# A change to a kernel

A Trainium2 kernel in Tile for eight cores. Each change is traced through the code before it is run; then its result is given, and at the end why.

## The inputs

From the reference program:

~~~python
D_MODEL = 1024
BATCH = 1
SEQ = 512
DEPTH = 1
HEAD_DIM = 64
N_HEADS = D_MODEL // HEAD_DIM
ML_HEADS = N_HEADS // 4
FOX_HEADS = (N_HEADS - ML_HEADS) // 2
MOBA_HEADS = N_HEADS - ML_HEADS - FOX_HEADS
FOX_W = FOX_HEADS * HEAD_DIM
ML_W = ML_HEADS * HEAD_DIM
MOBA_W = MOBA_HEADS * HEAD_DIM
Q_BLOCK = 128
ML_CHUNK = 64
ML_CONV = 4
MOBA_BLOCK = 256
MOBA_TOPK = 3
ALIBI_MAX = 8.0
D_FF = ((8 * D_MODEL // 3 + 255) // 256) * 256
EPS = 1e-6
SPLIT_SIZES = (FOX_W, FOX_W, FOX_W, FOX_HEADS,
               ML_W, ML_W, ML_W, ML_HEADS, ML_HEADS, ML_W,
               MOBA_W, MOBA_W, MOBA_W)
IN_COLS = sum(SPLIT_SIZES)
kernel_name = 'hybrid_fox_mlstm_moba_block'
_drawn_inputs = setup_float32
def setup_float32(seed: int = 0) -> dict:
    key = jax.random.key(0)
    ks = jax.random.split(key, 22)
    n = jax.random.normal
    f32 = jnp.float32
    return {
        'x': n(ks[0], (BATCH, SEQ, D_MODEL), f32),
        'c': n(ks[1], (BATCH, D_MODEL), f32),
        'w_ada': n(ks[2], (DEPTH, D_MODEL, 6 * D_MODEL), f32) * (0.5 * D_MODEL ** -0.5),
        'b_ada': n(ks[3], (DEPTH, 6 * D_MODEL), f32) * 0.01,
        'norm1_g': 1.0 + 0.02 * n(ks[4], (DEPTH, D_MODEL), f32),
        'norm2_g': 1.0 + 0.02 * n(ks[5], (DEPTH, D_MODEL), f32),
        'w_in': n(ks[6], (DEPTH, D_MODEL, IN_COLS), f32) * D_MODEL ** -0.5,
        'fox_f_bias': 2.0 + 0.1 * n(ks[7], (DEPTH, FOX_HEADS), f32),
        'fox_q_g': 1.0 + 0.02 * n(ks[8], (DEPTH, HEAD_DIM), f32),
        'fox_k_g': 1.0 + 0.02 * n(ks[9], (DEPTH, HEAD_DIM), f32),
        'ml_conv_w': n(ks[10], (DEPTH, ML_CONV, 2 * ML_W), f32) * ML_CONV ** -0.5,
        'ml_conv_b': 0.01 * n(ks[11], (DEPTH, 2 * ML_W), f32),
        'ml_i_bias': 0.1 * n(ks[12], (DEPTH, ML_HEADS), f32),
        'ml_f_bias': 3.0 + 0.1 * n(ks[13], (DEPTH, ML_HEADS), f32),
        'ml_h_g': 1.0 + 0.02 * n(ks[14], (DEPTH, ML_W), f32),
        'moba_q_g': 1.0 + 0.02 * n(ks[15], (DEPTH, HEAD_DIM), f32),
        'moba_k_g': 1.0 + 0.02 * n(ks[16], (DEPTH, HEAD_DIM), f32),
        'w_out': n(ks[17], (DEPTH, D_MODEL, D_MODEL), f32) * D_MODEL ** -0.5,
        'w_gate_up': n(ks[18], (DEPTH, D_MODEL, 2 * D_FF), f32) * D_MODEL ** -0.5,
        'w_down': n(ks[19], (DEPTH, D_FF, D_MODEL), f32) * D_FF ** -0.5,
    }
def setup_float32(seed=0):
    import zlib
    import numpy as np
    out = dict(_drawn_inputs(seed))
    spreads = {}
    factors = {'b_ada': 5.728,
     'norm1_g': 8.0,
     'norm2_g': 8.0,
     'fox_f_bias': 8.0,
     'fox_q_g': 8.0,
     'fox_k_g': 8.0,
     'ml_conv_b': 64.0,
     'ml_i_bias': 64.0,
     'ml_f_bias': 8.0,
     'ml_h_g': 51.671,
     'moba_q_g': 8.0,
     'moba_k_g': 8.0}
    for name, (base, spread) in spreads.items():
        noise = np.random.default_rng([zlib.crc32(name.encode()), seed]).standard_normal(out[name].shape)
        drawn = base * np.exp(spread * noise) if base else spread * noise
        out[name] = __import__('jax').numpy.asarray(drawn.astype(out[name].dtype))
    for name, factor in factors.items():
        out[name] = (out[name] * factor).astype(out[name].dtype)
    return out
def setup_inputs():
    return {k: jnp.asarray(v).astype(jnp.bfloat16) for k, v in setup_float32(0).items()}
~~~

## The kernel

This version passes the check below. Parts that the changes do not touch are left out, as marked.

~~~python
import numpy as np
import ml_dtypes
from concourse import mybir
import concourse.bass as bass
BF = mybir.dt.bfloat16
F = mybir.dt.float32
H = mybir.dt.float16
A = mybir.AluOpType
ACT = mybir.ActivationFunctionType
X = mybir.AxisListType.X
EN = mybir.EngineType
G = [list(range(8))]
CORES = ("core_a", "core_b", "hbm")
EPS = 1e-6
NEG = -1e30
def input_shard_spec():
    return {
        "w_ada": (None, CORES, None),
        "c": (None, CORES),
        "x": (None, CORES, None),
    }
def _const_tables():
# ... lines 23 to 41 left out
def kernel(tc, ins, outs):
    nc = tc.nc
    out = outs[0]
    pe, ve, ac, po, sp = nc.tensor, nc.vector, nc.scalar, nc.gpsimd, nc.sync
# ... lines 46 to 52 left out
    def gate(d, on):
        tc.add_manual_dep(d.ins, on.ins.name, sync_dep, reason="load held behind an exchange")
    def exchange(*sends):
        with tc.collective(replica_groups=G, shared_outs=[o for _, o, _ in sends], sems=len(sends)) as cc:
            incs = []
            for sem, (kind, o, i) in zip(cc.sems, sends):
                pat = {"repeat": "R p f -> S p R f"} if kind == "gather" else {"rearrange": "R p S f -> S p R f"}
                incs.append(cc.remote_dma_broadcast_einops(o, i, remote_sem=sem, **pat))
            for sem, inc, (_, o, _) in zip(cc.sems, incs, sends):
                cc.wait_inc(sem, inc, acquire=[o])
    with tc.sbuf_pool(name="sb", bufs=1) as sb, tc.psum_pool(name="ps", bufs=1) as pp, \
            tc.manual_schedule(engines={EN.PE, EN.DVE, EN.Activation, EN.Pool, EN.SP}):
        def bank(i, shape, dt, name):
            return pp.tile(shape, dt, tag=f"b{i}", name=name)
        def T(shape, dt, name):
            return sb.tile(shape, dt, name=name)
# ... lines 69 to 76 left out
        ac.dma_start(out=xo[64:128, :], in_=ins["x"][0][:, 512:1024])
# ... lines 78 to 89 left out
        wq = T([128, 8, 512], BF, "wq")
        wg = T([128, 8, 6], BF, "wg")
# ... lines 92 to 96 left out
        ct = T([128, 10], F, "ct")
# ... lines 98 to 115 left out
        ve.memset(zf[:], 0.0)
        def warm(n, bk, name):
            wb = bank(bk, [128, 512], F, name)
            for _ in range(n):
                pe.matmul(wb[:], wrm[:, 0:128], wrm[:], start=True, stop=True)
        junk = T([128, 512], BF, "junk")
        ss = T([128, 1], F, "ss")
        ac.activation(out=junk[:], in_=xo[:], func=ACT.Square, accum_out=ss[:])
        small = bank(7, [128, 512], F, "small0")
        pe.matmul(small[:, 0:1], pair_f[:], ss[:], start=True, stop=True)
        sce = T([128, 1], F, "sce")
        ac.activation(out=sce[:], in_=ccol[:], func=ACT.Exp, scale=-1.0)
        rr = T([128, 1], F, "rr")
        ac.activation(out=rr[:], in_=small[:, 0:1], func=ACT.Ln, scale=1.0 / 1024, bias=epsc[:])
        ac.activation(out=rr[:], in_=rr[:], func=ACT.Exp, scale=-0.5)
        sc1p = T([128, 1], F, "sc1p")
        ve.tensor_scalar(out=sc1p[:], in0=sce[:], scalar1=1.0, scalar2=None, op0=A.add)
        scr = T([128, 1], F, "scr")
        ve.reciprocal(out=scr[:], in_=sc1p[:])
        sct = T([128, 1], BF, "sct")
        ve.tensor_tensor(out=sct[:], in0=ccol[:], in1=scr[:], op=A.mult)
        ident_h = T([128, 128], H, "ident_h")
        ve.tensor_copy(out=ident_h[:], in_=ident)
        xn = T([128, 512], H, "xn")
        ve.tensor_scalar(out=xn[:], in0=xo[:], scalar1=rr[:], scalar2=None, op0=A.mult)
        xT = bank(1, [128, 4, 128], H, "xT")
        for j in range(4):
            pe.transpose(xT[:, j, :], xn[:, j * 128:(j + 1) * 128], ident_h[:])
        ms1 = T([128, 16], F, "ms1")
        for j in range(16):
            pe.matmul(small[:, 16 + j:17 + j], wada[:, j * 128:(j + 1) * 128], sct[:], start=True, stop=True)
        xs = T([128, 4, 128], H, "xs")
        ve.tensor_copy(out=xs[:, 0:2, :], in_=xT[:, 0:2, :])
        ve.tensor_copy(out=ms1[:], in_=small[:, 16:32])
        last_xs = ve.tensor_copy(out=xs[:, 2:4, :], in_=xT[:, 2:4, :])
        vps = bank(2, [128, 64], BF, "vps")
        pe.transpose(vps[:], rows[:], ident[0:64, 0:64])
        vecs = T([128, 64], F, "vecs")
        ve.tensor_copy(out=vecs[:], in_=vps[:])
        warm(8, 0, "wrm0")
        mg1 = T([128, 8, 16], F, "mg1")
        xg = T([128, 2, 8, 256], H, "xg")
        exchange(("gather", mg1[:], ms1[:]), *(("gather", xg[:, a], xs[:, 2 * a:2 * a + 2, :].rearrange("p j t -> p (j t)")) for a in range(2)))
        gate(sp.dma_start(out=wq[:, :, 128:256], in_=w_in[:, :, bass.ds(k_off, 128)]), last_xs)
        cf = T([128, 384], F, "cf")
        sp.dma_start(out=cf[:], in_=f_t[:, :])
        sp.dma_start(out=wq[:, :, 256:384], in_=w_in[:, :, bass.ds(v_off, 128)])
        gains = T([64, 4], BF, "gains")
        for n, nm in enumerate(("fox_q_g", "fox_k_g", "moba_q_g", "moba_k_g")):
            sp.dma_start(out=gains[:, n:n + 1], in_=ins[nm].rearrange("o k -> k o"))
        cvw = T([128, 2, 4], BF, "cvw")
        cvb = T([128, 2], BF, "cvb")
        for t in range(2):
            sp.dma_start(out=cvw[:, t, :], in_=ins["ml_conv_w"][0].rearrange("j c -> c j")[bass.ds(pm2 * 128 + t * 256, 128), :])
            sp.dma_start(out=cvb[:, t:t + 1], in_=ins["ml_conv_b"].rearrange("o k -> k o")[bass.ds(pm2 * 128 + t * 256, 128), :])
        sp.dma_start(out=wq[:, :, 384:512], in_=w_in[:, :, bass.ds(o_off, 128)])
        hg = T([128, 128], BF, "hg")
        sp.dma_start(out=hg[:], in_=ins["ml_h_g"][0:1, bass.ds(pm2 * 128, 128)].to_broadcast([128, 128]))
# ... lines 174 to 177 left out
        chunk_row = [0, 128, 256, 640, 768, 896, 384, 512]
        for ch in range(8):
            sp.dma_start(out=wo[:, ch, :], in_=w_out[chunk_row[ch]:chunk_row[ch] + 128, :])
        KA = ((0, 4, 1, 5), (2, 6, 3, 7))
        KO = KA[0] + KA[1]
# ... lines 183 to 185 left out
        def load_gu(n):
            return sp.dma_start(out=wgu[:, KO[n]], in_=wgu_d[KO[n]][:, :, bass.ds(gu_off, 352)])
        for n in range(4):
            load_gu(n)
        wd = T([128, 3, 8, 1024], BF, "wd")
        w_down = ins["w_down"][0].rearrange("(r q) n -> q r n", r=8)
        MT = ((0, 128), (128, 128), (256, 96))
        wd_list = [(j, r) for j in range(3) for r in range(8)]
        def load_wd(n):
            j, r = wd_list[n]
            q0, qn = MT[j]
            return sp.dma_start(out=wd[0:qn, j, r, :], in_=w_down[q0:q0 + qn, r, :])
        ident_f = cf[:, 0:128]
        tri_f = cf[:, 128:256]
        mask_t = cf[:, 256:384]
        qk = T([128, 4, 2, 2, 67], H, "qk")
        rawp = T([128, 2, 515], BF, "rawp")
        vaug = T([128, 4, 2, 66], BF, "vaug")
        kg = T([128, 1], F, "kg")
        mr1 = T([128, 16], F, "mr1")
        mod1 = T([128, 16], F, "mod1")
        a1 = T([128, 8], F, "a1")
        hnT = T([128, 8, 512], H, "hnT")
        NWARM = (5, 5)
        ve.memset(qk[:, :, 0, :, 64:65], 0.0)
        ve.memset(qk[:, :, 0, :, 65:67], 1.0)
        ve.memset(qk[:, :, 1, :, 64:65], 1.0)
        ve.memset(rawp[:, :, 0:3], 0.0)
        ve.memset(vaug[:, :, :, 64:65], 1.0)
        ve.memset(kg[:], 1.0)
        def front(arm):
            warm(NWARM[arm], 0, f"wrmb{arm}")
            ve.tensor_reduce(out=mr1[:], in_=mg1[:].rearrange("p r f -> p f r"), op=A.add, axis=X)
            ve.tensor_tensor(out=mod1[:], in0=mr1[:], in1=vecs[:, 0:16], op=A.add)
            ve.scalar_tensor_tensor(out=a1[:], in0=mod1[:, 8:16], scalar=1.0, in1=vecs[:, 48:56], op0=A.add, op1=A.mult)
            for a in range(2):
                for n, ch in enumerate(KA[a]):
                    o_ = hnT[:, ch, :].rearrange("p (r t) -> p r t", r=8)
                    i_ = xg[:, a, :, n * 64:(n + 1) * 64]
                    if n < 3:
                        ve.tensor_scalar(out=o_, in0=i_, scalar1=a1[:, ch:ch + 1], scalar2=mod1[:, ch:ch + 1], op0=A.mult, op1=A.add)
                    else:
                        ac.activation(out=o_, in_=i_, func=ACT.Identity, scale=a1[:, ch:ch + 1], bias=mod1[:, ch:ch + 1])
        yT = T([128, 512], BF, "yT")
        yn = T([128, 4, 128], BF, "yn")
        ms2 = T([128, 32], F, "ms2")
        def gates(small):
            for tb in range(4):
                for n, kk in enumerate(KO):
                    pe.matmul(small[:, tb * 6:tb * 6 + 6], hnT[:, kk, tb * 128:(tb + 1) * 128], wg[:, kk, :], start=(n == 0), stop=(n == 7))
            return small[:, 0:24].rearrange("p (a b) -> p a b", a=4)
        def mod2_partial(small):
            for j in range(32):
                pe.matmul(small[:, 64 + j:65 + j], wada[:, (16 + j) * 128:(17 + j) * 128], sct[:], start=True, stop=True)
        class LogSig:
            def __init__(self, T, fx, pre):
                self.mn = T([128, 4, 2], F, pre + "mn")
                ve.tensor_scalar(out=self.mn[:], in0=fx[:], scalar1=0.0, scalar2=None, op0=A.min)
                na = T([128, 4, 2], F, pre + "na")
                ve.scalar_tensor_tensor(out=na[:], in0=self.mn[:], scalar=2.0, in1=fx[:], op0=A.mult, op1=A.subtract)
                ex = T([128, 4, 2], F, pre + "ex")
                ac.activation(out=ex[:], in_=na[:], func=ACT.Exp)
                self.l1 = T([128, 4, 2], F, pre + "l1")
                ac.activation(out=self.l1[:], in_=ex[:], func=ACT.Ln, bias=1.0)
                self.lf = T([128, 4, 2], F, pre + "lf")
                self.pf = T([128, 3, 2], F, pre + "pf")
            def prefix(self):
                lf, pf = self.lf, self.pf
                ve.tensor_tensor(out=lf[:], in0=self.mn[:], in1=self.l1[:], op=A.subtract)
                ve.tensor_copy(out=pf[:, 0, :], in_=lf[:, 0, :])
                ve.tensor_tensor(out=pf[:, 1, :], in0=lf[:, 0, :], in1=lf[:, 1, :], op=A.add)
                ve.tensor_tensor(out=pf[:, 2, :], in0=pf[:, 1, :], in1=lf[:, 2, :], op=A.add)
            def cumsum(self, small):
                cum = small[:, 32:40].rearrange("p (a b) -> p a b", a=4)
                pe.matmul(cum, tri_f, self.lf[:], start=True, stop=False)
                pe.matmul(cum[:, 1:4, :], ones_f[:], self.pf[:], start=False, stop=True)
                return cum
        with tc.If(pid > 5, preferred_fallthrough_block=True), tc.sbuf_pool(name="sm", bufs=1, reuse_waits="tile") as sa:
            def TA(shape, dt, name):
                return sa.tile(shape, dt, name=name)
            front(1)
            small = bank(7, [128, 512], F, "small2")
            fg = gates(small)
            fx = TA([128, 4, 2], F, "mfx")
            ve.tensor_tensor(out=fx[:], in0=fg[:, :, 4:6], in1=gb[:, 2:4].unsqueeze(1).to_broadcast([128, 4, 2]), op=A.add)
            ls = LogSig(TA, fx, "m")
            ac.preload_act_table_set("exp_and_others")
            ix = TA([128, 4, 2], F, "mix")
            ve.tensor_tensor(out=ix[:], in0=fg[:, :, 0:2], in1=gb[:, 4:6].unsqueeze(1).to_broadcast([128, 4, 2]), op=A.add)
            ls.prefix()
            def raw_proj(t):
                raw = bank(t, [128, 512], F, f"raw{t}")
                for n, kk in enumerate(KO):
                    pe.matmul(raw[:], wq[:, kk, t * 128:(t + 1) * 128], hnT[:, kk, :], start=(n == 0), stop=(n == 7))
                if t == 0:
                    ve.tensor_copy(out=rawp[:, t, 3:515], in_=raw[:])
                else:
                    ac.copy(out=rawp[:, t, 3:515], in_=raw[:])
            raw_proj(0)
            cum = ls.cumsum(small)
            Fc = TA([128, 4, 2], F, "Fc")
            ve.tensor_copy(out=Fc[:], in_=cum)
            u = TA([128, 4, 2], F, "u")
            ve.tensor_tensor(out=u[:], in0=ix[:], in1=Fc[:], op=A.subtract)
            u16 = TA([128, 2, 2, 4], H, "u16")
            u16f = TA([128, 2, 4], F, "u16f")
            ve.tensor_scalar(out=u16f[:], in0=u[:].rearrange("p t h -> p h t"), scalar1=1.0 / 16, scalar2=None, op0=A.mult)
            ve.tensor_copy(out=u16[:, 0], in_=u16f[:])
            ve.tensor_tensor(out=u16[:, 1], in0=u16f[:], in1=u16[:, 0], op=A.subtract)
            ident16 = TA([128, 128], H, "ident16")
            ve.tensor_scalar(out=ident16[:], in0=ident, scalar1=16.0, scalar2=None, op0=A.mult)
            cvwf = TA([128, 10], F, "cvwf")
            ve.tensor_copy(out=cvwf[:, 0:8], in_=cvw[:].rearrange("p t j -> p (t j)"))
            ve.tensor_copy(out=cvwf[:, 8:10], in_=cvb[:])
            cdg = TA([128, 10, 128], BF, "cdg")
            one_b = TA([128, 1], BF, "one_b")
            ve.memset(one_b[:], 1.0)
            cln = TA([128, 2], F, "cln")
            ve.memset(cln[:, 0:1], float(np.log(EPS)))
            ve.memset(cln[:, 1:2], 1e-36)
            for j in range(10):
                ve.tensor_scalar(out=cdg[:, j, :], in0=ident, scalar1=cvwf[:, j:j + 1], scalar2=None, op0=A.mult)
            raw_proj(1)
            Mb = [TA([128, 512], F, f"Mb{h}") for h in range(2)]
            Md = [TA([128, 4, 128], F, f"Md{h}") for h in range(2)]
            Um = [TA([128, 4, 128], F, f"Um{h}") for h in range(2)]
            for h in range(2):
                po.tensor_tensor(out=Um[h][:], in0=mask_t.unsqueeze(1).to_broadcast([128, 4, 128]), in1=u[:, :, h:h + 1].to_broadcast([128, 4, 128]), op=A.subtract)
            def running_max(h):
                ub = bank(5 + h, [128, 512], F, f"ub{h}")
                for tb in range(4):
                    for part in range(2):
                        pe.matmul(ub[:, tb * 128:(tb + 1) * 128], u16[:, part, h, tb:tb + 1].to_broadcast([128, 128]), ident16[:], start=(part == 0), stop=(part == 1))
                ve.tensor_tensor_scan(out=Mb[h][:], data0=ub[:], data1=zf[:].to_broadcast([128, 512]), initial=0.0, op0=A.max, op1=A.max)
                po.tensor_tensor(out=Md[h][:], in0=Mb[h][:].rearrange("p (a b) -> p a b", a=4), in1=Um[h][:], op=A.add)
            cvs = []
            cth = []
            qkb = []
            def conv(t):
                cv = bank(2 + t, [128, 512], F, f"cv{t}")
                for j in range(4):
                    pe.matmul(cv[:], cdg[:, t * 4 + j, :], rawp[:, t, j:j + 512], start=(j == 0), stop=False)
                pe.matmul(cv[:], cdg[:, 8 + t, :], one_b[:].to_broadcast([128, 512]), start=False, stop=True)
                cvs.append(cv)
            def conv_tanh(t):
                th_ = TA([128, 512], F, f"cth{t}")
                ac.activation(out=th_[:], in_=cvs[t][:], func=ACT.Tanh, scale=0.5)
                cth.append(th_)
            def conv_silu(t):
                qb_ = TA([128, 512], BF, f"mq{t}")
                ve.scalar_tensor_tensor(out=qb_[:], in0=cth[t][:], scalar=1.0, in1=cvs[t][:], op0=A.add, op1=A.mult)
                qkb.append(qb_)
            D = [TA([128, 4, 512], H, f"D{h}") for h in range(2)]
            Dd = [TA([128, 4, 128], H, f"Dd{h}") for h in range(2)]
            PT = [TA([128, 4, 512], BF, f"mPT{h}") for h in range(2)]
# ... lines 341 to 347 left out
            def vo(tb):
                ps = bank((4, 0, 6, 4)[tb], [128, 256], F, f"vo{tb}")
                for n, kk in enumerate(KO):
                    pe.matmul(ps[:], hnT[:, kk, tb * 128:(tb + 1) * 128], wq[:, kk, 256:512], start=(n == 0), stop=(n == 7))
                return ps
            def vo_out(tb, ps):
                ac.copy(out=vaug[:, tb, :, 0:64], in_=ps[:, 0:128].rearrange("p (h d) -> p h d", h=2))
                ac.activation(out=th[:, tb, :], in_=ps[:, 128:256], func=ACT.Tanh, scale=0.5)
            def decay_off(h):
                for sbk in range(3):
                    ac.activation(out=D[h][:, sbk, (sbk + 1) * 128:512], in_=Mb[h][:, (sbk + 1) * 128:512], func=ACT.Exp, scale=-1.0, bias=u[:, sbk, h:h + 1])
            def decay_diag(h):
                ac.activation(out=Dd[h][:], in_=Md[h][:], func=ACT.Exp, scale=-1.0)
            def scores(h, sbk, bk):
                s = bank(bk, [128, 512], F, f"ms{sbk}{h}")
                pe.matmul(s[:, sbk * 128:512], qkb[1][h * 64:(h + 1) * 64, sbk * 128:(sbk + 1) * 128], qkb[0][h * 64:(h + 1) * 64, sbk * 128:512], start=True, stop=True)
                if sbk < 3:
                    ve.scalar_tensor_tensor(out=PT[h][:, sbk, (sbk + 1) * 128:512], in0=s[:, (sbk + 1) * 128:512], scalar=0.125 / 4, in1=D[h][:, sbk, (sbk + 1) * 128:512], op0=A.mult, op1=A.mult)
                ve.scalar_tensor_tensor(out=PT[h][:, sbk, sbk * 128:(sbk + 1) * 128], in0=s[:, sbk * 128:(sbk + 1) * 128], scalar=0.125 / 4, in1=Dd[h][:, sbk, :], op0=A.mult, op1=A.mult)
# ... lines 367 to 388 left out
            v3 = vo(3)
            for tb, ps in ((1, v1), (2, v2), (3, v3)):
                vo_out(tb, ps)
            ac.preload_act_table_set("natural_log_exp_and_others")
            hps = [bank((0, 1)[h], [128, 4, 66], F, f"mhps{h}") for h in range(2)]
            def weigh(h):
                for jb in range(4):
                    for sbk in range(jb + 1):
                        pe.matmul(hps[h][:, jb, 0:65], PT[h][:, sbk, jb * 128:(jb + 1) * 128], vaug[:, sbk, h, 0:65], start=(sbk == 0), stop=(sbk == jb))
                ac.activation(out=hsq[:, :, h, :], in_=hps[h][:, :, 0:65], func=ACT.Square)
            weigh(0)
            weigh(1)
            mod2_partial(small)
            ms_ = TA([128, 4, 2], F, "msum")
            Mn = TA([128, 4, 2], F, "Mn")
            for h in range(2):
                ve.tensor_reduce(out=Mn[:, :, h], in_=Um[h][:], op=A.add, axis=X)
            ve.tensor_tensor(out=ms_[:], in0=Mn[:], in1=Fc[:], op=A.add)
            em2 = TA([128, 4, 2], F, "em2")
            ac.activation(out=em2[:], in_=ms_[:], func=ACT.Exp, scale=-2.0, bias=cln[:, 0:1])
            ve.scalar_tensor_tensor(out=go[:], in0=th[:], scalar=1.0, in1=hg[:].unsqueeze(1).to_broadcast([128, 4, 128]), op0=A.add, op1=A.mult)
            for h in range(2):
                ve.tensor_reduce(out=hss[:, :, h], in_=hsq[:, :, h, 0:64], op=A.add, axis=X)
            ve.scalar_tensor_tensor(out=zz[:], in0=hsq[:, :, :, 64], scalar=EPS, in1=em2[:], op0=A.mult, op1=A.max)
            ve.scalar_tensor_tensor(out=zz[:], in0=hss[:], scalar=1.0 / 64, in1=zz[:], op0=A.mult, op1=A.add)
            ac.activation(out=rz[:], in_=zz[:], func=ACT.Ln, bias=cln[:, 1:2])
            ac.activation(out=rz[:], in_=rz[:], func=ACT.Exp, scale=-0.5)
            for h in range(2):
                ve.scalar_tensor_tensor(out=hgo[:, :, h, :], in0=hps[h][:, :, 0:64], scalar=0.5, in1=go[:, :, h * 64:(h + 1) * 64], op0=A.mult, op1=A.mult)
            for a in range(2):
                aa = slice(2 * a, 2 * a + 2)
                ve.tensor_tensor(out=yn[:, aa].rearrange("p t (h d) -> p t h d", h=2), in0=hgo[:, aa], in1=rz[:, aa].unsqueeze(3).to_broadcast([128, 2, 2, 64]), op=A.mult)
            ac.copy(out=ms2[:], in_=small[:, 64:96])
        with tc.If(pid < 6, preferred_fallthrough_block=True), tc.sbuf_pool(name="sa", bufs=1, reuse_waits="tile") as sa:
            def TA(shape, dt, name):
                return sa.tile(shape, dt, name=name)
            front(0)
            small = bank(7, [128, 512], F, "small1")
            fg = gates(small)
            fx = TA([128, 4, 2], F, "fx")
            ve.tensor_tensor(out=fx[:], in0=fg[:, :, 0:2], in1=gb[:, 0:2].unsqueeze(1).to_broadcast([128, 4, 2]), op=A.add)
            ls = LogSig(TA, fx, "s")
            gp = TA([64, 2], F, "gp")
            ve.tensor_tensor(out=gp[:, 0:1], in0=gains[:, 0:1], in1=gains[:, 1:2], op=A.mult)
            ve.tensor_tensor(out=gp[:, 1:2], in0=gains[:, 2:3], in1=gains[:, 3:4], op=A.mult)
            gd = TA([64, 1], F, "gd")
            ve.tensor_tensor(out=gd[:], in0=gp[:, 0:1], in1=gp[:, 1:2], op=A.subtract)
            gs = TA([64, 1], F, "gs")
            ve.scalar_tensor_tensor(out=gs[:], in0=gd[:], scalar=ct[0:64, 0:1], in1=gp[:, 1:2], op0=A.mult, op1=A.add)
            ve.tensor_scalar(out=kg[0:64, :], in0=gs[:], scalar1=0.125 / 16, scalar2=None, op0=A.mult)
            sq = TA([128, 4, 256], F, "sq")
            ssq = TA([128, 4, 4], F, "ssq")
            lq = TA([128, 4, 4], F, "lq")
            rq = TA([128, 4, 4], F, "rq")
            qkT = [bank(2 + h, [128, 2, 512], H, f"qkT{h}") for h in range(2)]
            qks_all = TA([128, 2, 2, 512], H, "qks")
            qks = [qks_all[:, h] for h in range(2)]
            ips = {}
            ips = {}
            def in_proj(tb):
                ps = ips[tb] = bank((0, 1, 4, 5)[tb], [128, 256], F, f"ips{tb}")
                for n, kk in enumerate(KO):
                    pe.matmul(ps[:], hnT[:, kk, tb * 128:(tb + 1) * 128], wq[:, kk, 0:256], start=(n == 0), stop=(n == 7))
            def stats(tb):
                ps = ips[tb]
                ac.activation(out=sq[:, tb, :], in_=ps[:, 0:256], func=ACT.Square)
                ve.tensor_reduce(out=ssq[:, tb, :], in_=sq[:, tb, :].rearrange("p (g d) -> p g d", g=4), op=A.add, axis=X)
                ac.activation(out=lq[:, tb, :], in_=ssq[:, tb, :], func=ACT.Ln, scale=1.0 / 64, bias=epsc[:])
                ac.activation(out=rq[:, tb, :], in_=lq[:, tb, :], func=ACT.Exp, scale=-0.5)
            vps_ = []
            def v_proj(tb):
                if not vps_:
                    vps_.append(bank(6, [128, 4, 128], F, "vproj"))
                for n, kk in enumerate(KO):
                    pe.matmul(vps_[0][:, tb, :], hnT[:, kk, tb * 128:(tb + 1) * 128], wq[:, kk, 256:384], start=(n == 0), stop=(n == 7))
            def scale_qk(tb):
                ve.tensor_tensor(out=qk[:, tb].rearrange("p t h d -> p (t h) d")[:, :, 0:64], in0=ips[tb][:, 0:256].rearrange("p (g d) -> p g d", g=4), in1=rq[:, tb, :].unsqueeze(2).to_broadcast([128, 4, 64]), op=A.mult)
            def trans(tb):
                for h in range(2):
                    for t in range(2):
                        pe.transpose(qkT[h][0:67, t, tb * 128:(tb + 1) * 128], qk[:, tb, t, h, :], ident_h[:])
            def evac(a):
                for h in range(2):
                    ac.copy(out=qks[h][0:67, 0, a * 256:(a + 1) * 256], in_=qkT[h][0:67, 0, a * 256:(a + 1) * 256])
                    ve.tensor_scalar(out=qks[h][0:67, 1, a * 256:(a + 1) * 256], in0=qkT[h][0:67, 1, a * 256:(a + 1) * 256], scalar1=kg[0:67, :], scalar2=None, op0=A.mult)
            nmq = TA([128, 4, 2], H, "nmq")
            sbank = {}
            def row_mm(qb, h, bk):
                N = (qb + 1) * 128
                s = sbank[qb, h] = bank(bk, [128, 512], F, f"s{qb}{h}")
                pe.matmul(s[:, 0:N], qks[h][0:67, 0, qb * 128:(qb + 1) * 128], qks[h][0:67, 1, 0:N], start=True, stop=False)
                pe.matmul(s[:, N - 128:N], ident, mask_nat, start=False, stop=True)
            def row_red(qb, h):
                ve.tensor_reduce(out=nmq[:, qb, h:h + 1], in_=sbank[qb, h][:, 0:(qb + 1) * 128], op=A.max, axis=X, negate=True)
            def max_t(a, hs, bk, name):
                mrow = bank(bk, [128, 2, 512], H, name)
                for h in hs:
                    for qb in (2 * a, 2 * a + 1):
                        pe.transpose(mrow[64:65, h, (qb % 2) * 128:(qb % 2 + 1) * 128], nmq[:, qb, h:h + 1], ident_h[:])
                return mrow
            def max_copy(a, hs, mrow):
                hh = slice(hs[0], hs[-1] + 1)
                ve.tensor_copy(out=qks_all[64:65, hh, 0, a * 256:(a + 1) * 256], in_=mrow[64:65, hh, 0:256])
            def probs(h, kbs, a, bk, name):
                tot = sum(min(256, (2 * a + 2 - kb) * 128) for kb in kbs)
                s = bank(bk, [128, 512], F, "t" + name)
                o = 0
                pos = {}
# ... lines 497 to 503 left out
                    for i in range(n // 128):
                        pos[(q0 + i, kb)] = o + i * 128
                    o += n
                P = TA([128, o], BF, name)
                ac.activation(out=P[:], in_=s[:, 0:o], func=ACT.Exp, scale=16.0)
                return {key: P[:, c:c + 128] for key, c in pos.items()}
            hps = {}
            rl = TA([128, 2, 4], F, "rl")
            def weigh(h, a, blocks):
                for qb in (2 * a, 2 * a + 1):
                    for kb in range(qb + 1):
                        pe.matmul(hps[h][:, qb, 0:65], blocks[(qb, kb)], vaug[:, kb, h, 0:65], start=(kb == 0), stop=(kb == qb))
                qs = slice(2 * a, 2 * a + 2)
                ve.reciprocal(out=rl[:, h, qs], in_=hps[h][:, qs, 64])
                ve.tensor_tensor(out=yn[:, qs, h * 64:(h + 1) * 64], in0=hps[h][:, qs, 0:64], in1=rl[:, h, qs].unsqueeze(2).to_broadcast([128, 2, 64]), op=A.mult)
            in_proj(0)
            ls.prefix()
            stats(0)
            in_proj(1)
            cum = ls.cumsum(small)
            scale_qk(0)
            stats(1)
            ncum = TA([128, 4, 2], F, "ncum")
            ve.scalar_tensor_tensor(out=ncum[:], in0=cum, scalar=ct[:, 1:2], in1=ct[:, 2:10].rearrange("p (a b) -> p a b", a=4), op0=A.mult, op1=A.add)
            r1 = TA([128, 4, 2], F, "r1")
            ve.tensor_copy(out=qk[:, :, 1, :, 65], in_=ncum[:])
            ve.tensor_tensor(out=r1[:], in0=ncum[:], in1=qk[:, :, 1, :, 65], op=A.subtract)
            ve.tensor_copy(out=qk[:, :, 1, :, 66], in_=r1[:])
            scale_qk(1)
            in_proj(2)
            stats(2)
            trans(0)
            trans(1)
            in_proj(3)
            scale_qk(2)
            evac(0)
            trans(2)
            row_mm(0, 0, 0)
            row_mm(0, 1, 1)
            row_mm(1, 0, 4)
            for tb in range(3):
                v_proj(tb)
            row_mm(1, 1, 0)
            stats(3)
            row_red(0, 0)
            row_red(0, 1)
            scale_qk(3)
            row_red(1, 0)
            row_red(1, 1)
            trans(3)
            evac(1)
            mA = max_t(0, (0, 1), 2, "mrowA")
            row_mm(2, 0, 0)
            row_mm(3, 0, 1)
            row_mm(2, 1, 4)
            row_mm(3, 1, 5)
            v_proj(3)
            max_copy(0, (0, 1), mA)
            row_red(2, 0)
            row_red(3, 0)
            bA0 = probs(0, (0, 1), 0, 3, "PA0")
            mB = max_t(1, (0,), 2, "mrowB")
            row_red(2, 1)
            max_copy(1, (0,), mB)
            row_red(3, 1)
            bA1 = probs(1, (0, 1), 0, 3, "PA1")
            ac.copy(out=vaug[:, :, :, 0:64], in_=vps_[0][:].rearrange("p t (h d) -> p t h d", h=2))
            bB0 = probs(0, (0, 1), 1, 0, "PB0")
            bB0.update(probs(0, (2, 3), 1, 1, "PC0"))
            mod2_partial(small)
            mC = max_t(1, (1,), 2, "mrowC")
            max_copy(1, (1,), mC)
            bB1 = probs(1, (0, 1), 1, 4, "PB1")
            bB1.update(probs(1, (2, 3), 1, 5, "PC1"))
            ac.copy(out=ms2[:], in_=small[:, 64:96])
            hps = {h: bank((6, 3)[h], [128, 4, 66], F, f"hps{h}") for h in range(2)}
            weigh(0, 0, bA0)
            weigh(1, 0, bA1)
            weigh(0, 1, bB0)
            weigh(1, 1, bB1)
        yps = [bank((4, 7)[a], [128, 256], BF, f"yps{a}") for a in range(2)]
        for a in range(2):
            for i in range(2):
                pe.transpose(yps[a][:, i * 128:(i + 1) * 128], yn[:, 2 * a + i, :], ident)
        ac.copy(out=yT[:, 0:256], in_=yps[0][:])
        arm_done = ve.tensor_copy(out=yT[:, 256:512], in_=yps[1][:])
        yall = T([128, 8, 64], BF, "yall")
# ... lines 591 to 595 left out
        NW = 7
        for n in range(NW):
            load_wd(n)
        warm(4, 5, "wrm2")
        ops = [bank(c, [128, 256], F, f"ops{c}") for c in range(2)]
        def out_proj(c):
            for ch in range(8):
                for hf in range(2):
                    pe.matmul(ops[c][hf * 64:(hf + 1) * 64, :], yall[:, ch, :], wo[:, ch, hf * 512 + c * 256:hf * 512 + c * 256 + 256], start=(ch == 0), stop=(ch == 7))
        mr2 = T([128, 32], F, "mr2")
        ve.tensor_reduce(out=mr2[:], in_=mg2[:].rearrange("p r f -> p f r"), op=A.add, axis=X)
        mod2 = T([128, 32], F, "mod2")
        ve.tensor_tensor(out=mod2[:], in0=mr2[:], in1=vecs[:, 16:48], op=A.add)
        m2h = T([128, 32], H, "m2h")
        ve.tensor_copy(out=m2h[:], in_=mod2[:])
        ve.scalar_tensor_tensor(out=m2h[:, 16:24], in0=mod2[:, 16:24], scalar=1.0, in1=vecs[:, 56:64], op0=A.add, op1=A.mult)
        def row_bcast(n, bk):
            gps = bank(bk, [128, 512], F, f"gps{n}")
            for ch in range(8):
                hf = ch // 4
                pe.matmul(gps[hf * 64:(hf + 1) * 64, (ch % 4) * 128:(ch % 4 + 1) * 128], m2h[:, n * 8 + ch:n * 8 + ch + 1].to_broadcast([128, 64]), ident_h[:], start=True, stop=True)
            return gps
        def in_sbuf(gps, n):
            gt = T([128, 512], F, f"gt{n}")
            ac.copy(out=gt[:], in_=gps[:])
            return gt
        out_proj(0)
# ... lines 623 to 630 left out
        for c in range(2):
            cs = slice(c * 256, (c + 1) * 256)
            ve.tensor_tensor(out=x2[:, cs], in0=ops[c][:], in1=g1[:, cs], op=A.mult)
            ve.tensor_tensor(out=x2[:, cs], in0=x2[:, cs], in1=xo[:, cs], op=A.add)
            ac.activation(out=junk[:, cs], in_=x2[:, cs], func=ACT.Square, accum_out=s2[:, c:c + 1])
        s2p = bank(6, [128, 1], F, "s2p")
        for c in range(2):
            pe.matmul(s2p[:], pair_f[:], s2[:, c:c + 1], start=(c == 0), stop=(c == 1))
        ve.tensor_tensor(out=x2a[:], in0=x2[:], in1=a2p[:], op=A.mult)
        r2_ = T([128, 1], F, "r2_")
        ac.activation(out=r2_[:], in_=s2p[:], func=ACT.Ln, scale=1.0 / 1024, bias=epsc[:])
        ac.activation(out=r2_[:], in_=r2_[:], func=ACT.Exp, scale=-0.5)
        hmn = T([128, 512], BF, "hmn")
        tps = [bank(7 - c, [128, 2, 128], BF, f"tps{c}") for c in range(2)]
        hm = T([128, 2, 256], BF, "hm")
        hall = T([128, 2, 8, 256], BF, "hall")
        for c in range(2):
            cs = slice(c * 256, (c + 1) * 256)
            ve.scalar_tensor_tensor(out=hmn[:, cs], in0=x2a[:, cs], scalar=r2_[:], in1=b2p[:, cs], op0=A.mult, op1=A.add)
            for j in (2 * c, 2 * c + 1):
                pe.transpose(tps[c][:, j - 2 * c, :], hmn[:, j * 128:(j + 1) * 128], ident)
        for c in range(2):
            src = tps[c][:].rearrange("p a b -> p (a b)")
            if c == 0:
                ac.copy(out=hm[:, c, :], in_=src)
            else:
                last_hm = ve.tensor_copy(out=hm[:, c, :], in_=src)
        ac.preload_act_table_set("silu_and_others")
# ... lines 659 to 661 left out
        for n in range(NW + 1, 24):
            load_wd(n)
        warm(6, 6, "wrm3")
        hT = T([128, 3, 512], BF, "hT")
        hd = T([128, 3, 8, 64], BF, "hd")
        pgu = [[bank(2 * m + t, [128, 512], F, f"pgu{m}{t}") for t in range(2)] for m in range(3)]
        for a in range(2):
            for m, (q0, qn) in enumerate(MT):
# ... lines 670 to 678 left out
        def down(m, c):
            qn = MT[m][1]
            for r in range(8):
                for hf in range(2):
                    pe.matmul(dps[c][hf * 64:(hf + 1) * 64, :], hd[0:qn, m, r, :], wd[0:qn, m, r, hf * 512 + c * 256:hf * 512 + c * 256 + 256], start=(m == 0 and r == 0), stop=(m == 2 and r == 7))
# ... lines 684 to 700 left out
~~~

## The check

Each version is built for the chip and then run in the instruction-level simulator with its race detector on. The run must end, and the outputs must be finite and agree with the reference within bounds. A version can fail by a data race, a semaphore race, a deadlock, NaN or inf, wrong values, a read of memory that it has not written, or a refusal by the build. The simulator fills memory that was never written with NaN and refuses most reads of bytes that still belong to an earlier tile. Tile gives a tile its slot at its first write; tiles of one tag take their slots in the order in which the code first writes them, while other ready work may be reordered; a deadlock over slots is found when the kernel is built. The race detector takes semaphore waits and drains, with what follows from them, as order. Queue order serves between TensorE's matmuls and transposes, except in the row-tile case below; on another engine it does not order a compute instruction's write after an earlier compute instruction's read, whatever the distance. It also counts as data races, when nothing orders them, two engines on one PSUM bank and 32-partition quadrant, reads included; two matmuls from different row tiles of one tiling mode into one bank and quadrant; and two Pool instructions in which different Q7 cores both read or both write the same 16 partitions, the cores being counted from each operand's start partition. A wait on an engine's compute instruction covers its earlier compute instructions. Most reads of SBUF or PSUM bytes last written under another tensor's name are refused, padding included.

## Change 1, to the kernel above

~~~diff
--- before.py
+++ after.py
@@ -206,33 +206,31 @@
         mod1 = T([128, 16], F, "mod1")
         a1 = T([128, 8], F, "a1")
         hnT = T([128, 8, 512], H, "hnT")
-        NWARM = (5, 5)
         ve.memset(qk[:, :, 0, :, 64:65], 0.0)
         ve.memset(qk[:, :, 0, :, 65:67], 1.0)
         ve.memset(qk[:, :, 1, :, 64:65], 1.0)
         ve.memset(rawp[:, :, 0:3], 0.0)
         ve.memset(vaug[:, :, :, 64:65], 1.0)
         ve.memset(kg[:], 1.0)
-        def front(arm):
-            warm(NWARM[arm], 0, f"wrmb{arm}")
-            ve.tensor_reduce(out=mr1[:], in_=mg1[:].rearrange("p r f -> p f r"), op=A.add, axis=X)
-            ve.tensor_tensor(out=mod1[:], in0=mr1[:], in1=vecs[:, 0:16], op=A.add)
-            ve.scalar_tensor_tensor(out=a1[:], in0=mod1[:, 8:16], scalar=1.0, in1=vecs[:, 48:56], op0=A.add, op1=A.mult)
-            for a in range(2):
-                for n, ch in enumerate(KA[a]):
-                    o_ = hnT[:, ch, :].rearrange("p (r t) -> p r t", r=8)
-                    i_ = xg[:, a, :, n * 64:(n + 1) * 64]
-                    if n < 3:
-                        ve.tensor_scalar(out=o_, in0=i_, scalar1=a1[:, ch:ch + 1], scalar2=mod1[:, ch:ch + 1], op0=A.mult, op1=A.add)
-                    else:
-                        ac.activation(out=o_, in_=i_, func=ACT.Identity, scale=a1[:, ch:ch + 1], bias=mod1[:, ch:ch + 1])
+        ve.tensor_reduce(out=mr1[:], in_=mg1[:].rearrange("p r f -> p f r"), op=A.add, axis=X)
+        ve.tensor_tensor(out=mod1[:], in0=mr1[:], in1=vecs[:, 0:16], op=A.add)
+        ve.scalar_tensor_tensor(out=a1[:], in0=mod1[:, 8:16], scalar=1.0, in1=vecs[:, 48:56], op0=A.add, op1=A.mult)
+        for a in range(2):
+            for n, ch in enumerate(KA[a]):
+                o_ = hnT[:, ch, :].rearrange("p (r t) -> p r t", r=8)
+                i_ = xg[:, a, :, n * 64:(n + 1) * 64]
+                if n < 3:
+                    ve.tensor_scalar(out=o_, in0=i_, scalar1=a1[:, ch:ch + 1], scalar2=mod1[:, ch:ch + 1], op0=A.mult, op1=A.add)
+                else:
+                    ac.activation(out=o_, in_=i_, func=ACT.Identity, scale=a1[:, ch:ch + 1], bias=mod1[:, ch:ch + 1])
         yT = T([128, 512], BF, "yT")
         yn = T([128, 4, 128], BF, "yn")
         ms2 = T([128, 32], F, "ms2")
-        def gates(small):
-            for tb in range(4):
-                for n, kk in enumerate(KO):
-                    pe.matmul(small[:, tb * 6:tb * 6 + 6], hnT[:, kk, tb * 128:(tb + 1) * 128], wg[:, kk, :], start=(n == 0), stop=(n == 7))
+        def gates(small, also):
+            for n, kk in enumerate(KO):
+                also(n, kk)
+                for tb in range(4):
+                    pe.matmul(small[:, tb * 6:tb * 6 + 6], hnT[:, kk, tb * 128:(tb + 1) * 128], wg[:, kk, :], start=(n == 0 and tb == 0), stop=(n == 7 and tb == 3))
             return small[:, 0:24].rearrange("p (a b) -> p a b", a=4)
         def mod2_partial(small):
             for j in range(32):
@@ -263,26 +261,22 @@
         with tc.If(pid > 5, preferred_fallthrough_block=True), tc.sbuf_pool(name="sm", bufs=1, reuse_waits="tile") as sa:
             def TA(shape, dt, name):
                 return sa.tile(shape, dt, name=name)
-            front(1)
             small = bank(7, [128, 512], F, "small2")
-            fg = gates(small)
+            raw0 = bank(0, [128, 512], F, "raw0")
+            fg = gates(small, lambda n, kk: pe.matmul(raw0[:], wq[:, kk, 0:128], hnT[:, kk, :], start=(n == 0), stop=(n == 7)))
             fx = TA([128, 4, 2], F, "mfx")
             ve.tensor_tensor(out=fx[:], in0=fg[:, :, 4:6], in1=gb[:, 2:4].unsqueeze(1).to_broadcast([128, 4, 2]), op=A.add)
             ls = LogSig(TA, fx, "m")
             ac.preload_act_table_set("exp_and_others")
             ix = TA([128, 4, 2], F, "mix")
             ve.tensor_tensor(out=ix[:], in0=fg[:, :, 0:2], in1=gb[:, 4:6].unsqueeze(1).to_broadcast([128, 4, 2]), op=A.add)
+            ve.tensor_copy(out=rawp[:, 0, 3:515], in_=raw0[:])
             ls.prefix()
-            def raw_proj(t):
-                raw = bank(t, [128, 512], F, f"raw{t}")
-                for n, kk in enumerate(KO):
-                    pe.matmul(raw[:], wq[:, kk, t * 128:(t + 1) * 128], hnT[:, kk, :], start=(n == 0), stop=(n == 7))
-                if t == 0:
-                    ve.tensor_copy(out=rawp[:, t, 3:515], in_=raw[:])
-                else:
-                    ac.copy(out=rawp[:, t, 3:515], in_=raw[:])
-            raw_proj(0)
+            raw1 = bank(1, [128, 512], F, "raw1")
+            for n, kk in enumerate(KO):
+                pe.matmul(raw1[:], wq[:, kk, 128:256], hnT[:, kk, :], start=(n == 0), stop=(n == 7))
             cum = ls.cumsum(small)
+            ac.copy(out=rawp[:, 1, 3:515], in_=raw1[:])
             Fc = TA([128, 4, 2], F, "Fc")
             ve.tensor_copy(out=Fc[:], in_=cum)
             u = TA([128, 4, 2], F, "u")
@@ -305,7 +299,6 @@
             ve.memset(cln[:, 1:2], 1e-36)
             for j in range(10):
                 ve.tensor_scalar(out=cdg[:, j, :], in0=ident, scalar1=cvwf[:, j:j + 1], scalar2=None, op0=A.mult)
-            raw_proj(1)
             Mb = [TA([128, 512], F, f"Mb{h}") for h in range(2)]
             Md = [TA([128, 4, 128], F, f"Md{h}") for h in range(2)]
             Um = [TA([128, 4, 128], F, f"Um{h}") for h in range(2)]
@@ -422,20 +415,18 @@
         with tc.If(pid < 6, preferred_fallthrough_block=True), tc.sbuf_pool(name="sa", bufs=1, reuse_waits="tile") as sa:
             def TA(shape, dt, name):
                 return sa.tile(shape, dt, name=name)
-            front(0)
             small = bank(7, [128, 512], F, "small1")
-            fg = gates(small)
+            ips = [bank((0, 1, 4, 5)[tb], [128, 256], F, f"ips{tb}") for tb in range(4)]
+            def q_proj(n, kk):
+                for tb in range(4):
+                    pe.matmul(ips[tb][:, 0:128], hnT[:, kk, tb * 128:(tb + 1) * 128], wq[:, kk, 0:128], start=(n == 0), stop=(n == 7))
+            def k_proj(tb):
+                for n, kk in enumerate(KO):
+                    pe.matmul(ips[tb][:, 128:256], hnT[:, kk, tb * 128:(tb + 1) * 128], wq[:, kk, 128:256], start=(n == 0), stop=(n == 7))
+            fg = gates(small, q_proj)
             fx = TA([128, 4, 2], F, "fx")
             ve.tensor_tensor(out=fx[:], in0=fg[:, :, 0:2], in1=gb[:, 0:2].unsqueeze(1).to_broadcast([128, 4, 2]), op=A.add)
             ls = LogSig(TA, fx, "s")
-            gp = TA([64, 2], F, "gp")
-            ve.tensor_tensor(out=gp[:, 0:1], in0=gains[:, 0:1], in1=gains[:, 1:2], op=A.mult)
-            ve.tensor_tensor(out=gp[:, 1:2], in0=gains[:, 2:3], in1=gains[:, 3:4], op=A.mult)
-            gd = TA([64, 1], F, "gd")
-            ve.tensor_tensor(out=gd[:], in0=gp[:, 0:1], in1=gp[:, 1:2], op=A.subtract)
-            gs = TA([64, 1], F, "gs")
-            ve.scalar_tensor_tensor(out=gs[:], in0=gd[:], scalar=ct[0:64, 0:1], in1=gp[:, 1:2], op0=A.mult, op1=A.add)
-            ve.tensor_scalar(out=kg[0:64, :], in0=gs[:], scalar1=0.125 / 16, scalar2=None, op0=A.mult)
             sq = TA([128, 4, 256], F, "sq")
             ssq = TA([128, 4, 4], F, "ssq")
             lq = TA([128, 4, 4], F, "lq")
@@ -443,12 +434,6 @@
             qkT = [bank(2 + h, [128, 2, 512], H, f"qkT{h}") for h in range(2)]
             qks_all = TA([128, 2, 2, 512], H, "qks")
             qks = [qks_all[:, h] for h in range(2)]
-            ips = {}
-            ips = {}
-            def in_proj(tb):
-                ps = ips[tb] = bank((0, 1, 4, 5)[tb], [128, 256], F, f"ips{tb}")
-                for n, kk in enumerate(KO):
-                    pe.matmul(ps[:], hnT[:, kk, tb * 128:(tb + 1) * 128], wq[:, kk, 0:256], start=(n == 0), stop=(n == 7))
             def stats(tb):
                 ps = ips[tb]
                 ac.activation(out=sq[:, tb, :], in_=ps[:, 0:256], func=ACT.Square)
@@ -516,13 +501,23 @@
                 qs = slice(2 * a, 2 * a + 2)
                 ve.reciprocal(out=rl[:, h, qs], in_=hps[h][:, qs, 64])
                 ve.tensor_tensor(out=yn[:, qs, h * 64:(h + 1) * 64], in0=hps[h][:, qs, 0:64], in1=rl[:, h, qs].unsqueeze(2).to_broadcast([128, 2, 64]), op=A.mult)
-            in_proj(0)
             ls.prefix()
+            for tb in range(4):
+                k_proj(tb)
+            cum = ls.cumsum(small)
+            v_proj(0)
+            v_proj(1)
             stats(0)
-            in_proj(1)
-            cum = ls.cumsum(small)
             scale_qk(0)
             stats(1)
+            gp = TA([64, 2], F, "gp")
+            ve.tensor_tensor(out=gp[:, 0:1], in0=gains[:, 0:1], in1=gains[:, 1:2], op=A.mult)
+            ve.tensor_tensor(out=gp[:, 1:2], in0=gains[:, 2:3], in1=gains[:, 3:4], op=A.mult)
+            gd = TA([64, 1], F, "gd")
+            ve.tensor_tensor(out=gd[:], in0=gp[:, 0:1], in1=gp[:, 1:2], op=A.subtract)
+            gs = TA([64, 1], F, "gs")
+            ve.scalar_tensor_tensor(out=gs[:], in0=gd[:], scalar=ct[0:64, 0:1], in1=gp[:, 1:2], op0=A.mult, op1=A.add)
+            ve.tensor_scalar(out=kg[0:64, :], in0=gs[:], scalar1=0.125 / 16, scalar2=None, op0=A.mult)
             ncum = TA([128, 4, 2], F, "ncum")
             ve.scalar_tensor_tensor(out=ncum[:], in0=cum, scalar=ct[:, 1:2], in1=ct[:, 2:10].rearrange("p (a b) -> p a b", a=4), op0=A.mult, op1=A.add)
             r1 = TA([128, 4, 2], F, "r1")
@@ -530,34 +525,31 @@
             ve.tensor_tensor(out=r1[:], in0=ncum[:], in1=qk[:, :, 1, :, 65], op=A.subtract)
             ve.tensor_copy(out=qk[:, :, 1, :, 66], in_=r1[:])
             scale_qk(1)
-            in_proj(2)
-            stats(2)
             trans(0)
             trans(1)
-            in_proj(3)
+            stats(2)
+            evac(0)
             scale_qk(2)
-            evac(0)
+            stats(3)
             trans(2)
+            v_proj(2)
             row_mm(0, 0, 0)
             row_mm(0, 1, 1)
             row_mm(1, 0, 4)
-            for tb in range(3):
-                v_proj(tb)
-            row_mm(1, 1, 0)
-            stats(3)
+            scale_qk(3)
+            trans(3)
             row_red(0, 0)
             row_red(0, 1)
-            scale_qk(3)
             row_red(1, 0)
+            evac(1)
+            v_proj(3)
+            row_mm(1, 1, 0)
             row_red(1, 1)
-            trans(3)
-            evac(1)
             mA = max_t(0, (0, 1), 2, "mrowA")
             row_mm(2, 0, 0)
             row_mm(3, 0, 1)
             row_mm(2, 1, 4)
             row_mm(3, 1, 5)
-            v_proj(3)
             max_copy(0, (0, 1), mA)
             row_red(2, 0)
             row_red(3, 0)
~~~

### Trace

1. The diff, in order.
   - `NWARM` and `front` go. The same `mr1`/`mod1`/`a1`/`hnT` work now stands before both `tc.If` blocks, and the five bank 0 warm matmuls per arm go.
   - `gates` becomes chunk-outer, calls `also(n, kk)`, and has one start and one stop for bank 7 columns 0:24.
   - mLSTM arm: `raw0` (bank 0) interleaves with the gates. `raw1` (bank 1) goes ahead of `cumsum`. Both copies into `rawp` move.
   - Attention arm: `ips` in banks 0, 1, 4, 5 is split into `q_proj` (0:128) and `k_proj` (128:256). `gp`/`gd`/`gs`/`kg` move down. `v_proj`, `trans`, `evac`, `stats`, `row_mm` and `row_red` change places.

2. Hoisted front. It reads `mg1` and `xg`, both acquired by `cc.wait_inc(sem, inc, acquire=[o])` in `exchange`, which precedes it. It also reads `vecs`, written by `ve.tensor_copy(out=vecs[:], in_=vps[:])`. For a=0, n=0, ch=0 the input is `xg[:,0,:,0:64]`, 8x64, viewed against `hnT[:,0,:]` as 8x64. For a=1, n=3, ch=7 it is columns 192:256, on ScalarE. KA covers chunks 0,4,1,5,2,6,3,7, so all eight are written before either arm, on every core. The scalar operands are [128,1] fp32 and legal. The `kg`, `qk`, `rawp` and `vaug` memsets still come first.

3. Bank 0 without `wrmb`. Its prior tile is `wrm0`, finished by PE earlier. The next is `raw0` or `ips0`, with its first write by PE. No wait went with the warm tile apart from its own release, and nobody read it.

4. Gates flags. Does writing tb=1 with start=False add onto stale bits?
   - n=0, tb=0: `start=(n == 0 and tb == 0)` is True and the output is `small[:,0:6]` on 128 partitions. The Trainium skill's PSUM page says such a matmul clears the written bits of the whole 2 KiB bank in all four quadrants, then overwrites its own columns.
   - n=0, tb=1: columns 6:12 have clear bits, so they are overwritten and set. tb=2 and tb=3 do likewise at 12:18 and 18:24.
   - n=3, tb=2: the bits are set, so it adds. n=7, tb=3: it adds, and stop is True.
   - A start between these into bank 7 would break the sums. `also` writes only bank 0 in one arm and banks 0, 1, 4, 5 in the other. The four groups hold disjoint columns, which is the idiom that same page lists as working. Stop has no effect on the bits, so the missing stop for tb 0..2 is harmless to the sums.

5. Later starts in bank 7. `cumsum` writes 32:40 with start=True and clears bits, not data, after gate chunk 7. `fg` reads of 0:24 stay good. In the mLSTM arm `ix` reads `fg` before `cumsum` in code, and the same-bank dependency within `small` orders PE after that read. The second `cumsum` matmul has start=False over columns whose bits the first has just set, so it adds. `mod2_partial` at 64:96 has 32 single complete matmuls, long after `cum` was consumed.

6. q and k in one bank. `q_proj` at n=0 starts each of four banks once, and each bank receives only its own tb until n=7. Then `k_proj(0)` at n=0 clears bank 0's bits, with columns 0:128 complete and left as data. It overwrites 128:256 and accumulates through n=7. tb=3 does the same in bank 5. `stats(tb)` reads 0:256 only after both halves. Had k's start come between q chunks, q would have been lost; `gates` returns before `k_proj` is called.

7. mLSTM order. VectorE runs `fx`, the LogSig inputs, `ix`, the copy of `raw0`, then `ls.prefix()`. PE runs gates with raw0, then raw1, then `cumsum`, which needs `lf` and `pf`. Those need `l1` from ScalarE, queued before `ac.copy(out=rawp[:, 1, 3:515]...)`. No cycle appears. `conv` is defined below both copies, and `rawp` 0:3 is zeroed, so taps j=0..3 read 0..514 written. Later bank 0 and 1 users are `vo(1)` and `hps` among those of this arm whose bank numbers are printed, after both copies. Some lines around these are left out and are not in the diff.

8. Attention, first half. PE: gates and q, k 0..3, `cumsum`, v 0 and 1, trans 0 and 1. VectorE: prefix, reduce 0, scale 0, reduce 1, `kg` chain, `ncum`, the columns 65 and 66 of `qk`, scale 1. Trans 0 reads 67 columns. Column 64 and the q-side 65:67 come from memsets, k-side 65:67 from `ncum` and `r1`, and 0:64 from scale. All are written earlier in code. `gains` and `ct` are loaded before the arm.

9. Does moving `kg` leave `evac` with the old 1.0? The writer `ve.tensor_scalar(out=kg[0:64, :], ...)` now stands before `scale_qk(1)`, and `evac(0)` stands after `trans(1)`. The read sees the new rows 0:64, while 64:67 keep 1.0. The order holds.

10. Slot turnover in code order.
    - Bank 0: ips0, s00, s11, s20. s00 needs scale 0. s11 needs `row_red(0, 0)`. s20 needs `row_red(1, 1)`.
    - Bank 1: ips1, s01, s30. Bank 4: ips2, s10, s21. Bank 5: ips3, s31.
    - s10 waits for scale 2. On VectorE that follows reduce 2 and the k side of evac 0, which wait for PE trans 0 and 1, both already ahead of s10. ScalarE runs stats 2 before its part of evac 0, then stats 3.

11. Middle queue crossing. VectorE runs scale 3, red00, red01, red10, evac 1, red11. PE runs s00, s01, s10, trans 3, v 3, s11, mA. Evac 1 waits for trans 3, which waits for scale 3, earlier on VectorE. s11 waits for red00, earlier than evac 1. red11 waits for s11, whose needs are all met. mA in bank 2 needs qkT0 released by evac 1, and `nmq` from red11. s20 then needs red11 and evac 1. Every wait points backwards, so the deadlock question ends here.

12. Shared `qkT` banks. `trans(2)` writes columns 256:384 of the banks that `evac(0)` reads at 0:256. They are one tile, so same-bank pairs are serialised, evac 0 first. `evac(1)` reads 256:512 after trans 2 and 3. Evac's ScalarE and VectorE reads of one bank are serialised too. Is s11 fed? It reads q 128:256 and k 0:256, all from evac 0, and `max_copy(0)` overwrites row 64 only afterwards.

13. `v_proj`. Bank 6 gets tb=0, 1, 2, 3 in order. Each group is finished before the next start, so each `start` clears only bits of completed groups. `ac.copy` to `vaug` comes after tb=3, and `hps[0]` takes bank 6 only afterwards. The contraction is 128 rows everywhere in the moved projections, so no new row-tile pair meets in a bank. `probs` is partly left out and unchanged.

14. Weighing. No wait cycle, unwritten operand or unordered pair was found. The riskiest new access is `small[:, 6:24]` accumulated without its own start. It is closed by `start=(n == 0 and tb == 0)` clearing the whole bank first, with no other bank 7 start before n=7. Residual doubt lies in the instructions hoisted out of the conditional and in lines left out. The forecast is a pass.

Verdict before the run: it passes the check (chance of passing: 88 in 100).

### Result

The version passed the check.

## Why change 1 passed

A near version read memory that it had not written, or went out of bounds:

~~~text
concourse.bass_interp.WorkerFailure: Worker process crashed during simulation: 1 (exit code 1), 2 (exit code 1), 3 (exit code 1), 4 (exit code 1), 5 (exit code 1), 6 (exit code 1)
Worker 1 raised RuntimeError: Attempt to read data for sbuf tensor slf_808 (id: 101) accessed memory that's uninitialized
(The other workers' errors are in this exception's `raised`, and on stderr.)
~~~

From that version to this one:

~~~diff
--- before.py
+++ after.py
@@ -271,6 +271,6 @@
             ix = TA([128, 4, 2], F, "mix")
             ve.tensor_tensor(out=ix[:], in0=fg[:, :, 0:2], in1=gb[:, 4:6].unsqueeze(1).to_broadcast([128, 4, 2]), op=A.add)
+            ve.tensor_copy(out=rawp[:, 0, 3:515], in_=raw0[:])
             ls.prefix()
-            ve.tensor_copy(out=rawp[:, 0, 3:515], in_=raw0[:])
             raw1 = bank(1, [128, 512], F, "raw1")
             for n, kk in enumerate(KO):
@@ -502,4 +502,5 @@
                 ve.reciprocal(out=rl[:, h, qs], in_=hps[h][:, qs, 64])
                 ve.tensor_tensor(out=yn[:, qs, h * 64:(h + 1) * 64], in0=hps[h][:, qs, 0:64], in1=rl[:, h, qs].unsqueeze(2).to_broadcast([128, 2, 64]), op=A.mult)
+            ls.prefix()
             for tb in range(4):
                 k_proj(tb)
@@ -507,5 +508,4 @@
             v_proj(0)
             v_proj(1)
-            ls.prefix()
             stats(0)
             scale_qk(0)
~~~

The version most easily breaks in the attention arm, where `cum = ls.cumsum(small)` now follows four `k_proj` calls. `cumsum` makes PE read `self.lf[:]` and `self.pf[:]`. The only writer of both is `prefix`. The new order keeps `ls.prefix()` above `for tb in range(4): k_proj(tb)` and so above `cumsum`, and Tile turns that code order into a wait.

The near version called `ls.prefix()` after `cumsum`, `v_proj(0)` and `v_proj(1)`. At the matmul on `self.lf[:]` no write existed to depend on, so it read unwritten bytes. The message names `slf_808`, which is `pre + "lf"` with the prefix `"s"` from `LogSig(TA, fx, "s")`. Six workers crashed, likely the six cores that take `pid > 5` as false. The mLSTM arm had `ls.prefix()` before `cumsum` in both versions; there the two differ only in where `rawp[:, 0, 3:515]` is copied.

The rule is that a read must follow its writer in code order. It comes from the code and the message. The merged gate groups hold because of `start=(n == 0 and tb == 0)`: by the Trainium skill's PSUM page it clears the bank's written bits, and the other groups use disjoint columns.

The trace in hindsight. The forecast was right. Step 8 decides it, but thinly: it lists "VectorE: prefix" first and never says who writes `lf` and `pf` before the attention `cumsum`. Step 7 makes that check for the mLSTM arm only. Steps 4 to 6 close the accumulation risk soundly, and 10 and 11 the slot waits.

Step 7's "Later bank 0 and 1 users are `vo(1)` and `hps`" rests on left-out lines: `scores` takes its bank as `bk`, and its calls are not printed. Step 8's statement that `ct` is loaded before the arm also rests on left-out lines.

The pass settles, in the simulator, the doubt about the hoisted front and the left-out lines. Nothing was run on a chip.

To carry over. When a change moves a helper that reads tiles filled by a sibling helper, as `cumsum` reads what `prefix` writes, check in each arm separately that the writer's call still stands above the reader's.
